# A change to a kernel

A Trainium2 kernel in Tile. Each change is traced through the code before it is run; then its result is given, and at the end why.

## The inputs

From the reference program:

~~~python
D_MODEL = 2048
BATCH = 1
SEQ = 256
DEPTH = 1
FOX_HEADS = 8
FOX_HEAD_DIM = 128
FOX_WIDTH = FOX_HEADS * FOX_HEAD_DIM
ATTN_BLOCK = 128
MLSTM_HEADS = 4
MLSTM_QK_DIM = 128
MLSTM_V_DIM = 256
MLSTM_QK_WIDTH = MLSTM_HEADS * MLSTM_QK_DIM
MLSTM_V_WIDTH = MLSTM_HEADS * MLSTM_V_DIM
MLSTM_CONV = 4
MLSTM_CHUNK = 128
MIX_WIDTH = FOX_WIDTH + MLSTM_V_WIDTH
IN_SPLITS = (FOX_WIDTH, FOX_WIDTH, FOX_WIDTH, FOX_HEADS, MLSTM_QK_WIDTH, MLSTM_QK_WIDTH, MLSTM_V_WIDTH, MLSTM_HEADS, MLSTM_HEADS, MLSTM_V_WIDTH)
IN_WIDTH = 3 * FOX_WIDTH + FOX_HEADS + 2 * MLSTM_QK_WIDTH + 2 * MLSTM_V_WIDTH + 2 * MLSTM_HEADS
PEER_HEADS = 8
PEER_KEY_DIM = 256
PEER_N_KEYS = 128
PEER_TOPK = 16
PEER_N_EXPERTS = PEER_N_KEYS * PEER_N_KEYS
PEER_TOKEN_BLOCK = 128
NORM_EPS = 1e-6
MEM_LEN = 256
RMS_EPS = 1e-6
DN_HEAD_DIM = 128
DN_WIDTH = D_MODEL // 2
DN_HEADS = DN_WIDTH // DN_HEAD_DIM
DN_CONV = 4
DN_CHUNK = 64
RW_HEAD_DIM = 64
RW_WIDTH = D_MODEL - DN_WIDTH
RW_DECAY_LORA = 64
def setup_inputs(seed=0):
    out = dict(first_inputs(seed))
    for name, value in second_inputs(seed + 1).items():
        if name != "x":
            out[name + "_2"] = value
    return out
def setup_inputs(seed=0):
    import zlib
    import numpy as np
    out = dict(_drawn_inputs(seed))
    spreads = {}
    factors = {'mlstm_conv_b': 3.554,
     'mlstm_i_bias': 8.0,
     'mix_norm_w_2': 2.85,
     'dn_norm_w_2': 7.809,
     'rw_w2_2': 8.0,
     'rw_a0_2': 3.142,
     'rw_a2_2': 3.395,
     'rw_k_k_2': 4.561,
     'rw_k_a_2': 3.991,
     'rw_ln_w_2': 21.824,
     'rw_ln_b_2': 23.434,
     'xa_norm_w_2': 8.0,
     'mem_norm_w_2': 8.0,
     'ffn_norm_w_2': 12.386,
     'final_norm_w_2': 21.137}
    for name, (base, spread) in spreads.items():
        noise = np.random.default_rng([zlib.crc32(name.encode()), seed]).standard_normal(out[name].shape)
        drawn = base * np.exp(spread * noise) if base else spread * noise
        out[name] = jnp.asarray(drawn.astype(out[name].dtype))
    for name, factor in factors.items():
        out[name] = (out[name] * factor).astype(out[name].dtype)
    return out
~~~

## The kernel

This version passes the check below. Parts that the changes do not touch are left out, as marked.

~~~python
import itertools
from contextlib import ExitStack
import numpy as np
import concourse.bass as bass
import concourse.tile as tile
from concourse import mybir
from concourse.masks import make_identity
F32 = mybir.dt.float32
F32R = mybir.dt.float32r
U32 = mybir.dt.uint32
AF = mybir.ActivationFunctionType
ALU = mybir.AluOpType
# ... lines 13 to 15 left out
P = 128
T = 256
NB = 2
D = 2048
WT = 1024
KC = D // P
# ... lines 22 to 35 left out
COLS = [
    ("norm1", 16), ("foxn", 8), ("mln", 8), ("norm2", 16), ("mixn", 16), ("xan", 16), ("memn", 16),
    ("ffnn", 16), ("mlcw", 32), ("mlcb", 8), ("dncw", 96), ("mu", 26), ("w0", 8), ("a0", 8), ("kk", 8),
# ... lines 39 to 44 left out
    _o += _w
NCOLS = _o
ROLES = {
    "inv0": (2, ("iXT",)), "inv1": (2, ("iX",)), "inv2": (2, ("iT",)), "inv3": (2, ("iXt",)), "inv4": (2, ("iX6",)),
    "inv5": (2, ("iT6",)),
    "k0": (2, ("AR", "dkT")), "k1": (2, ("tok", "dt2")), "k2": (2, ("pv", "dt1")), "k3": (2, ("pr",)),
    "k4": (2, ("pk", "dAT")), "k5": (2, ("bt", "dQT")), "k6": (2, ("kt", "dkqa")), "k7": (2, ("E1", "dkqb")),
    "d0": (1, ("S", "dq0")), "d1": (1, ("E2", "dq1")), "d2": (1, ("tha", "dq2")),
    "e0": (1, ("kk", "dE")), "e1": (1, ("sq", "dEs")), "e2": (1, ("lw", "dt0")), "e3": (1, ("y", "dkb")),
# ... lines 54 to 60 stand in the diff
    while True:
        try:
            next(steps)
        except StopIteration as e:
            return e.value
def weave(jobs, rate, fill=iter(())):
    live = []
    due = 0.0
    def advance(n):
        for ch in list(live):
            for _ in range(n):
                try:
                    next(ch)
                except StopIteration:
                    live.remove(ch)
                    break
    for job, chain in jobs:
# ... lines 78 to 81 left out
        if chain is not None:
            live.append(chain)
# ... lines 84 to 87 left out
def weave_timed(jobs, fill, lat, step, piece):
# ... lines 89 to 112 left out
    for i, (job, chain) in enumerate(jobs):
        if chain is not None:
            run(fill, 1)
        for _ in (job if i < len(jobs) - 1 else itertools.chain(fill, job)):
            now += step
            advance()
        if chain is not None:
            live.append([now, chain])
    run(fill, 0)
class Net:
    def __init__(self, ctx, tc, a):
        self.tc = tc
# ... lines 125 to 132 stand in the diff
        self.pp = ctx.enter_context(tc.tile_pool(name="psum", bufs=1, space=PSUM))
        self.consts(ctx, tc)
    def nm(self, s):
        self.uid += 1
        return f"{s}_{self.uid}"
    def ct(self, shape, dt=F32, name="c"):
        n = self.nm(name)
        return self.cp.tile(shape, dt, name=n, tag=n, bufs=1)
    def ps(self, tag="B"):
        return self.pp.tile([P, 512], F32, tag=tag, name=self.nm("ps"), bufs={"A": 2, "B": 6}[tag])
# ... lines 143 to 160 left out
    def sel(self, out, in_, pattern, op, fill, base, cm):
        self.nc.gpsimd.affine_select(out=out, in_=in_, pattern=pattern, compare_op=op, fill=fill, base=base,
                                     channel_multiplier=cm)
    def col(self, name, i=0, n=1, p=P):
        o, w = COFF[name]
        return self.cols[:p, o + i:o + i + n]
    def load_x(self, src):
        self.x = []
        for b in range(NB):
            t = self.cp.tile([P, D], F32, tag="X", name=self.nm("x"), bufs=NB)
            self.nc.scalar.dma_start(t, src[b])
            self.x.append(t)
    def xh(self, k):
        return self.XH[:, k, :]
    def xl(self, k):
        return self.XL[:, k, :]
    def load_w(self, src):
# ... lines 178 to 181 left out
        self.keep(nc.scalar.activation(hi, raw, AF.Copy))
# ... lines 183 to 185 left out
    def lin_ws(self, *args, **kw):
        return drain(self.lin_ws_steps(*args, **kw))
    def lin_ws_steps(self, src, XH, XL, n=P, early=None, order=(0, 1)):
        ps = self.ps("A")
        o = ps[:n, :T]
        for i, g in enumerate(order):
            wt = early[g] if early else self.load_w(src[g])
# ... lines 193 to 199 left out
    def mm3(self, o, xh, xl, wh, wl, start, stop):
        nc = self.nc
        nc.tensor.matmul(o, xh, wh, start=start, stop=False)
        nc.tensor.matmul(o, xh, wl, start=False, stop=False)
        nc.tensor.matmul(o, xl, wh, start=False, stop=stop)
    def lin_xs(self, srcs, lhs):
        return drain(self.lin_xs_steps(srcs, lhs))
    def lin_xs_steps(self, srcs, lhs):
        pss = [self.ps() for _ in range(NB)]
        n = len(srcs)
        kt = WT // 512
        for g, src in enumerate(srcs):
            wh, wl = (w.rearrange("p (k n) -> p k n", n=512) for w in self.load_w(src))
            for kk in range(kt):
                xh, xl = lhs(g * kt + kk)
                for b in range(NB):
                    s = slice(b * P, b * P + P)
                    self.mm3(pss[b], xh[:, s], xl[:, s], wh[:, kk], wl[:, kk],
                             g == 0 and kk == 0, g == n - 1 and kk == kt - 1)
                yield
        return pss
# ... lines 221 to 223 left out
    def add_x(self, pss, dt, pool, post=None, r=None):
        nc = self.nc
        for b in range(NB):
            xs = self.x[b][:, dt * 512:dt * 512 + 512]
            if r is None:
                nc.vector.tensor_tensor(xs, pss[b], xs, ALU.add)
            else:
                nc.vector.scalar_tensor_tensor(xs, xs, r[:, b:b + 1], pss[b], ALU.mult, ALU.add)
            if post is not None:
                post(b, dt, pool)
    def stat_and_weigh(self, wrow, again):
        def post(b, dt, pool):
            nc = self.nc
            s = slice(dt * 512, dt * 512 + 512)
            xs = self.x[b][:, s]
            self.stat(b, dt, pool)
            nc.vector.tensor_tensor(xs, xs, wrow[:, s], ALU.mult)
            if again and b == 0:
                self.stat(b, dt, pool, ss=self.ssw)
            elif again:
                nc.vector.tensor_tensor_reduce(self.scratch(pool), xs, xs, 1.0, 0.0, ALU.mult, ALU.add,
                                               self.ssw[:, b, dt:dt + 1])
        return post
    def stat(self, b, dt, pool, x=None, ss=None):
        x = self.x if x is None else x
        ss = self.ss if ss is None else ss
        xb = x[b]
# ... lines 251 to 259 stand in the diff
        ss = self.ss if ss is None else ss
        v = pool.tile([P, NB], F32, tag="var", name=self.nm("var"), bufs=2)
        nc.vector.tensor_reduce(v, ss, AX.X, ALU.add)
        nc.vector.tensor_scalar(v, v, 1.0 / D, EPS, ALU.mult, ALU.add)
        out = pool.tile([P, NB], F32, tag="rstd", name=self.nm("rstd"), bufs=3)
        self.rpow(out, v)
        return out
    def norm_T(self, *args, **kw):
        drain(self.norm_T_steps(*args, **kw))
    def norm_T_steps(self, pool, wname, XH, XL, x=None, ss=None, r=None):
# ... lines 270 to 272 left out
        for c in range(4):
            xn = []
            for b in range(NB):
# ... lines 276 to 279 left out
                else:
                    nc.scalar.activation(t, xb[:, c * 512:c * 512 + 512], AF.Copy, scale=r[:, b:b + 1])
                xn.append(t)
            for q in range(4):
# ... lines 284 to 287 left out
                self.hilo_w(XH(k), XL(k), ps[:, :T], self.col(wname, k))
            yield
    def x_T(self, x, k, wname, hi, lo):
        ps = self.ps()
        for b in range(NB):
            self.nc.tensor.transpose(ps[:, b * P:b * P + P], x[b][:, k * P:k * P + P], self.ident)
        self.hilo_w(hi, lo, ps[:, :T], self.col(wname, k))
    def turn(self, dt, wname):
        for k in range(4 * dt, 4 * dt + 4):
            self.x_T(self.x, k, wname, self.xh(k), self.xl(k))
    def rms_row(self, pool):
        row = pool.tile([P, T], F32, name=self.nm("rrow"), bufs=1)
        self.as_row(row, self.rstd(pool))
        return row
    def as_row(self, out, r):
        ps = self.ps()
        for b in range(NB):
            self.nc.tensor.matmul(ps[:, b * P:b * P + P], r[:, b:b + 1].to_broadcast([P, P]), self.ident, start=True,
                                  stop=True)
        self.nc.vector.tensor_copy(out, ps[:, :T])
# ... lines 308 to 310 left out
    def hilo_w(self, hi, lo, ps, w):
        self.keep(self.nc.scalar.activation(hi, ps, AF.Copy, scale=w))
        self.keep(self.nc.vector.scalar_tensor_tensor(lo, ps, w, hi, ALU.mult, ALU.subtract))
    def hilo(self, hi, lo, src):
        self.nc.scalar.activation(hi, src, AF.Copy)
# ... lines 316 to 325 left out
    def block1(self):
        nc, tc, a = self.nc, self.tc, self.a
        with ExitStack() as ctx:
            bp = ctx.enter_context(tc.tile_pool(name="b1", bufs=1))
            wk = ctx.enter_context(tc.tile_pool(name="b1w", bufs=2))
            def T1(shape, dt=F32, name="t"):
                return bp.tile(shape, dt, name=self.nm(name), tag=self.nm(name), bufs=1)
# ... lines 333 to 339 left out
            early = []
            for dt in range(4):
                for k in range(4 * dt, 4 * dt + 4):
                    self.x_T(self.x, k, "norm1", self.xh(k), self.xl(k))
                if dt % 2:
                    early.append(self.load_w(a["w1s"][0, dt // 2]))
# ... lines 346 to 352 left out
            rc, rrow = self.rstd(wk), T1([P, T], F32, "rrow")
            rch = T1([P, NB], F32, "rch")
            nc.vector.tensor_scalar(rch, rc, 0.5, None, ALU.mult)
            self.as_row(rrow, rc)
            M = T1([P, KC, T], F32, "M")
# ... lines 358 to 364 left out
            def next_ws():
# ... lines 366 to 369 left out
            def lhs(k):
                return self.xh(k), self.xl(k)
# ... lines 372 to 380 left out
            def gates_in():
                psg = yield from self.lin_ws_steps(next_ws(), self.xh, self.xl, n=96, early=early)
                g96 = wk.tile([P, T], F32, tag="cacc", name=self.nm("g96"))[:96]
                nc.vector.tensor_tensor(g96, psg[:96, :T], rrow[:96], ALU.mult)
                nc.scalar.activation(xg, g96[:64], AF.Identity, bias=self.col("gate1", p=64))
                nc.vector.tensor_scalar(irow.rearrange("p b t -> p (b t)"), g96[64:64 + MH],
                                        self.cols[64:64 + MH, COFF["gate1"][0]:COFF["gate1"][0] + 1], None, ALU.add)
            def rows():
                lsg = T1([64, T], F32, "lsg")
                self.logsig(bp, lsg, xg, "1")
# ... lines 391 to 440 left out
            def conv_in(c):
                ps = yield from self.lin_ws_steps(next_ws(), self.xh, self.xl)
                t = wk.tile([P, T], F32, tag="craw", name=self.nm("craw"))
                nc.vector.tensor_tensor(t, ps[:, :T], rrow, ALU.mult)
                acc = wk.tile([P, T], F32, tag="cacc", name=self.nm("cacc"))
                self.conv(acc, t, [cwh[:, j * 8 + c:j * 8 + c + 1] for j in range(4)], cwh[:, 32 + c:33 + c])
                dst = mqk[c // 4][:, c % 4]
                self.silu(wk, dst, acc)
                if c < 4:
                    nc.vector.tensor_scalar(dst, dst, 128.0 ** -0.5, None, ALU.mult)
# ... lines 451 to 453 left out
            def v_in(nt):
                pss = yield from self.lin_xs_steps(xs_tile(nt), lhs)
                for b in range(NB):
                    nc.scalar.activation(vaug[:, b, 2 * nt:2 * nt + 2, :256],
                                         pss[b].rearrange("p (h d) -> p h d", h=2), AF.Copy, scale=rc[:, b:b + 1])
            sgo = T1([P, NB, MH, T], F32, "sgo")
            def o_in(nt):
                pss = yield from self.lin_xs_steps(xs_tile(2 + nt), lhs)
                for b in range(NB):
                    s = sgo[:, b, 2 * nt:2 * nt + 2, :]
                    nc.scalar.activation(s, pss[b].rearrange("p (h d) -> p h d", h=2), AF.Tanh,
                                         scale=rch[:, b:b + 1])
                    nc.vector.tensor_scalar(s, s, 0.5, 0.5, ALU.mult, ALU.add)
            def mlstm():
# ... lines 468 to 518 left out
                for c in range(8):
# ... lines 520 to 524 left out
                    nc.scalar.activation(M[:, 8 + c], ps[:, :T], AF.Copy, scale=self.col("mln", c))
            fv = T1([P, NB, 1024], F32, "fv")
            qk = {}
            def fv_in(nt):
                pss = yield from self.lin_xs_steps(xs_tile(4 + nt), lhs)
                for b in range(NB):
                    nc.scalar.activation(fv[:, b, nt * 512:nt * 512 + 512], pss[b], AF.Copy, scale=rc[:, b:b + 1])
            def qk_in(h):
                psq = yield from self.lin_ws_steps(next_ws(), self.xh, self.xl)
                qT = wk.tile([P, T], F32, tag="fq", name=self.nm("fq"))
                nc.vector.scalar_tensor_tensor(qT, psq[:, :T], 128.0 ** -0.5, rrow, ALU.mult, ALU.mult)
                psk = yield from self.lin_ws_steps(next_ws(), self.xh, self.xl)
                kT = wk.tile([P, T], F32, tag="fk", name=self.nm("fk"))
                nc.vector.tensor_tensor(kT, psk[:, :T], rrow, ALU.mult)
                qk[h] = qT, kT
            jobs = [(gates_in(), rows())] + [(conv_in(c), None) for c in range(8)]
            jobs += [(v_in(0), None), (v_in(1), None), (o_in(0), None), (o_in(1), mlstm()), (fv_in(0), None),
                     (fv_in(1), None)]
            jobs += [(qk_in(h), self.fox_head(wk, h, qk, Fr, fsel, cmask, fv, M)) for h in range(FOXH)]
            jobs.append((self.out_proj_steps(wk, a["wo1"], M, xv, (1,)), None))
            weave_timed(jobs, iter(()), 1.2, 1.31, 0.3)
            self.out_proj(wk, a["wo1"], M, None, (0,))
    def out_proj(self, *args):
        drain(self.out_proj_steps(*args))
    def out_proj_steps(self, pool, w, M, xsrc, halves=(1, 0), r=None, turn=None):
        if xsrc is not None:
            self.load_x(xsrc)
        for half in halves:
            for q in range(4):
                s = slice(8 * half + 2 * q, 8 * half + 2 * q + 2)
                self.hilo(self.XH[:, s], self.XL[:, s], M[:, s])
            last = None
            for dt in (2, 3, 0, 1):
                pss = yield from self.lin_xs_steps([w[dt, 4 * half + g] for g in range(4)],
                                                   lambda k: (self.xh(8 * half + k), self.xl(8 * half + k)))
                if turn and half == 0 and last is not None:
                    self.turn(last, turn)
                last = dt
                self.add_x(pss, dt, pool, self.stat if half == 0 else None, r if half else None)
            if turn and half == 0:
                self.turn(last, turn)
    def conv(self, acc, ps, w, bias):
        nc = self.nc
        if bias is None:
            nc.scalar.activation(acc, ps[:, :T], AF.Copy, scale=w[3])
        else:
            nc.scalar.activation(acc, ps[:, :T], AF.Identity, scale=w[3], bias=bias)
        for s in range(1, 4):
            nc.vector.scalar_tensor_tensor(acc[:, s:], ps[:, :T - s], w[3 - s], acc[:, s:], ALU.mult, ALU.add)
# ... lines 574 to 577 left out
    def fox_head(self, wk, h, qk, Fr, fsel, cmask, fv, M):
# ... lines 579 to 581 left out
        ps = self.ps()
# ... lines 583 to 623 left out
        nc.scalar.activation(M[:, h], psT[:, :T], AF.Copy, scale=self.col("foxn", h))
    def peer(self):
        nc, tc, a = self.nc, self.tc, self.a
        with ExitStack() as ctx:
            bp = ctx.enter_context(tc.tile_pool(name="pe", bufs=1))
            wk = ctx.enter_context(tc.tile_pool(name="pew", bufs=2))
            dp = self.dp
            def T1(shape, dt=F32, name="t"):
                return bp.tile(shape, dt, name=self.nm(name), tag=self.nm(name), bufs=1)
# ... lines 633 to 637 left out
            self.norm_T(wk, "norm2", self.xh, self.xl)
# ... lines 639 to 641 left out
            def wq_in(h):
                ssb = wk.tile([P, NB, 2, P], F32, tag="ssb", name=self.nm("ssb"))
                qs = []
                for p_ in range(2):
                    ps = yield from self.lin_ws_steps(a["pwq"][2 * h + p_], self.xh, self.xl)
                    q = wk.tile([P, T], F32, tag="pq", name=self.nm("pq"), bufs=3)
                    nc.scalar.copy(q, ps[:, :T])
                    qs.append(q)
                pss = self.ps()
                for b in range(NB):
                    for p_ in range(2):
                        i = b * 2 + p_
                        nc.tensor.matmul(pss[:, i * P:i * P + P], qs[p_][:, b * P:b * P + P], keysT[:, p_, :],
                                         start=True, stop=True)
                nc.scalar.copy(ssb.rearrange("p b c n -> p (b c n)"), pss)
                scores[h] = ssb
            def topk(h):
                ssb = scores[h]
                for b in range(NB):
                    st = wk.tile([P, 2, TOPK], F32, tag="st", name=self.nm("st"))
                    it = wk.tile([P, 2, TOPK], U32, tag="it", name=self.nm("it"))
                    for p_ in range(2):
                        self.top16(wk, st[:, p_], it[:, p_], ssb[:, b, p_], P)
                        yield
                    itf = wk.tile([P, 2, TOPK], F32, tag="itf", name=self.nm("itf"))
                    nc.vector.tensor_copy(itf, it)
                    cand = wk.tile([P, TOPK, TOPK], F32, tag="cand", name=self.nm("cand"))
                    nc.vector.tensor_tensor(cand, st[:, 0].unsqueeze(2).to_broadcast([P, TOPK, TOPK]),
                                            st[:, 1].unsqueeze(1).to_broadcast([P, TOPK, TOPK]), ALU.add)
                    yield
                    pos = wk.tile([P, TOPK], U32, tag="pos", name=self.nm("pos"))
                    self.top16(wk, gt[b][:, h], pos, cand.rearrange("p a b -> p (a b)"), 256)
                    yield
                    ab = wk.tile([P, 2, TOPK], U32, tag="ab", name=self.nm("ab"))
                    nc.vector.tensor_scalar(ab[:, 0], pos, 4, None, ALU.logical_shift_right)
                    nc.vector.tensor_scalar(ab[:, 1], pos, 15, None, ALU.bitwise_and)
                    abf = wk.tile([P, 2, TOPK], F32, tag="abf", name=self.nm("abf"))
                    nc.vector.tensor_copy(abf, ab)
                    eq = wk.tile([P, 2, TOPK, TOPK], F32, tag="eq", name=self.nm("eq"), bufs=1)
                    nc.vector.tensor_tensor(
                        eq.rearrange("p w k n -> p (w k) n"),
                        abf.rearrange("p w k -> p (w k)").unsqueeze(2).to_broadcast([P, 2 * TOPK, TOPK]),
                        iota[:, :TOPK].unsqueeze(1).to_broadcast([P, 2 * TOPK, TOPK]), ALU.is_equal)
                    yield
                    for w in range(2):
                        nc.gpsimd.tensor_tensor(eq[:, w], eq[:, w],
                                                itf[:, w].unsqueeze(1).to_broadcast([P, TOPK, TOPK]), ALU.mult)
                    yield
                    for w in range(2):
                        nc.vector.tensor_reduce(ij[w][b][:, h], eq[:, w], AX.X, ALU.add)
            def pre_steps(j, tag, bufs):
                ps = yield from self.lin_ws_steps(a["pu"][j], self.xh, self.xl)
                t = wk.tile([P, T], F32, tag=tag, name=self.nm("act"), bufs=bufs)
                nc.scalar.activation(t, ps[:, :T], AF.Gelu)
                return t
            ahead = []
            def ahead_in():
                for j in range(NACT + 16):
                    t = yield from pre_steps(j, *(("act", NACT) if j < NACT else ("ah", 16) if j < NACT + 8 else
                                                  ("al", 16)))
                    ahead.append(t)
# ... lines 703 to 709 stand in the diff
            gT = T1([P, T], F32, "gT")
            def one_hots():
                for b in range(NB):
                    g = gt[b]
                    mx = wk.tile([P, PH, 1], F32, tag="gmx", name=self.nm("gmx"))
                    nc.vector.tensor_reduce(mx, g, AX.X, ALU.max)
                    nc.vector.tensor_sub(g, g, mx.to_broadcast([P, PH, TOPK]))
                    nc.scalar.activation(g, g, AF.Exp)
# ... lines 718 to 722 left out
                for src, dst in ((ij[0], iT), (ij[1], jT), (gt, gT)):
# ... lines 724 to 726 left out
                    nc.vector.tensor_copy(dst, ps[:, :T])
                shape = [P, 4, P]
                io4 = iota.unsqueeze(1).to_broadcast(shape)
                for tb in range(16):
                    stg = wk.tile([P, P, 16], F32, tag="G", name=self.nm("stg"), bufs=2)
                    for q in range(4):
# ... lines 733 to 736 left out
                        oi = wk.tile(shape, F32, tag="scr", name=self.nm("oi"), bufs=4)
# ... lines 738 to 741 left out
                        for r in range(4):
                            nc.scalar.activation(og[:, r], oj[:, r], AF.Copy, scale=gT[:, t0 + r:t0 + r + 1])
# ... lines 744 to 750 left out
            weave([((), one_hots()), (early, None)], 1.0)
            gtile = [None]
            wrow = []
            def act(j):
                if j == P - 8:
                    wrow.append(wk.tile([P, D], F32, tag="G", name=self.nm("wrow"), bufs=2))
                    nc.scalar.dma_start(wrow[0], a["fnw"].partition_broadcast(P))
                if j % 8 == 0:
                    gtile[0] = wk.tile([P, 16, 8, 16], F32, tag="G", name=self.nm("G"), bufs=2)
                    nc.gpsimd.dma_start(gtile[0].rearrange("p b j t -> p b (j t)"), Gd[j // 8])
                t = ahead[j] if j < len(ahead) else drain(pre_steps(j, "act", NACT))
                t3 = t.rearrange("p (b t) -> p b t", b=16)
# ... lines 763 to 769 stand in the diff
        nc.vector.max_index(idx[:, :8], vals[:, :8], src)
        rest = pool.tile([P, 256], F32, tag="rest", name=self.nm("rest"))
# ... lines 772 to 778 stand in the diff
                t = act(g * jg + jj)
                hi = pool.tile([P, T], F32R, tag="ah", name=self.nm("ah"), bufs=bufs)
                lo = pool.tile([P, T], F32R, tag="al", name=self.nm("al"), bufs=bufs)
                self.hilo(hi, lo, t)
# ... lines 783 to 789 stand in the diff
        ss = self.ct([P, NB, 4], name="mss")
        mv = a["mem"].rearrange("(b p) d -> p b d", p=P)
        for b in range(NB):
            t = wk.tile([P, D], F32, tag="G", name=self.nm("m"), bufs=2)
            nc.scalar.dma_start(t, mv[:, b, :])
            m.append(t)
            for dt in range(4):
                self.stat(b, dt, wk, m, ss)
        H = [wk.tile([P, T], F32R, tag="ah", name=self.nm("mh"), bufs=16) for _ in range(KC)]
        L = [wk.tile([P, T], F32R, tag="al", name=self.nm("ml"), bufs=16) for _ in range(KC)]
# ... lines 800 to 804 left out
        rrow = wk.tile([P, T], F32, tag="rrow", name=self.nm("mr"), bufs=1)
        self.as_row(rrow, r)
        yield
        for h in range(XAH):
            ps = yield from self.lin_ws_steps(a["xk"][h], lambda k: H[k], lambda k: L[k])
            t = wk.tile([P, T], F32, tag="pq", name=self.nm("mk"), bufs=3)
            nc.vector.tensor_tensor(t, ps[:, :T], rrow, ALU.mult)
            nc.gpsimd.dma_start(self.kvd[:, 0, h * T:h * T + T], t)
        pss = yield from self.lin_xs_steps([a["xv"][g] for g in range(8)], lambda k: (H[k], L[k]))
        for b in range(NB):
            t = wk.tile([P, 512], F32, tag="ssb", name=self.nm("mv"))
            nc.scalar.activation(t, pss[b], AF.Copy, scale=r[:, b:b + 1])
            nc.gpsimd.dma_start(self.kvd[:, 1, b * 512:b * 512 + 512], t)
    def block2(self):
        nc, tc, a = self.nc, self.tc, self.a
        with ExitStack() as ctx:
            bp = ctx.enter_context(tc.tile_pool(name="b2", bufs=1))
            wk = ctx.enter_context(tc.tile_pool(name="b2w", bufs=2))
# ... lines 823 to 830 stand in the diff
            nc.vector.tensor_reduce(v.rearrange("p a b -> p (a b)"), self.ss2, AX.X, ALU.add)
            nc.vector.tensor_scalar(v, v, 1.0 / D, None, ALU.mult)
            nc.vector.tensor_scalar(v[:, 0], v[:, 0], EPS, None, ALU.add)
# ... lines 834 to 841 stand in the diff
                tris = T1([P, P], F32, "tris")
                self.sel(tris, self.ones, [[1, P]], ALU.is_gt, 0.0, 0, -1)
                self.lvm = {}
                def fold(m, name):
                    f = T1([P, 32], F32, name)
                    nc.vector.tensor_reduce(f, m.rearrange("p (q n) -> p n q", q=4), AX.X, ALU.add)
                    return f
                mk = self.role(wk, "th", (P, T))
# ... lines 850 to 875 left out
                dcw = T1([P, 96], F32, "dcw")
                nc.vector.tensor_scalar(dcw, self.col("dncw", 0, 96), 0.5, None, ALU.mult)
                pre = T1([P, 58], F32, "pre")
                nc.vector.tensor_scalar(pre[:, 0:26], self.col("mu", 0, 26), -1.0, 1.0, ALU.mult, ALU.add)
                nc.vector.tensor_scalar(pre[:, 26:34], self.col("w0", 0, 8), 0.5, None, ALU.mult)
                nc.vector.tensor_scalar(pre[:, 34:42], self.col("a0", 0, 8), 0.5, None, ALU.mult)
                nc.vector.tensor_scalar(pre[:, 42:50], self.col("ka", 0, 8), 0.5, None, ALU.mult)
                nc.vector.tensor_scalar(pre[:, 50:58], self.col("ka", 0, 8), -0.5, 1.0, ALU.mult, ALU.add)
                self.pre = pre
            ws = [0]
            def next_ws():
                ws[0] += 1
                return a["w2s"][ws[0] - 1]
            pw = T1([64, T], F32, "pw")
# ... lines 890 to 901 stand in the diff
            rwt, dnt = {}, {}
            def next_z(n=[0]):
                n[0] += 1
                return a["w2s"][2 + 3 * RWP + 1 + 3 * DNH + n[0] - 1]
            def rw_in(c):
                lora, g2 = self.role(wk, "lw", (64, 2, P)), self.role(wk, "g2", (P, P))
                nc.scalar.dma_start(lora, a["lora"][c])
                nc.scalar.dma_start(g2, a["g2"][c])
                rwt[c] = [lora, g2]
# ... lines 911 to 917 stand in the diff
                for i in range(3):
                    t = self.role(wk, f"dq{i}", (P, 2, T))
                    for h in range(2):
# ... lines 921 to 948 stand in the diff
            self.logsig(bp, t, gr, "2")
            ea = T1([DNH, 1], F32, "ea")
            nc.scalar.activation(ea, self.col("dnal", p=DNH), AF.Exp)
            nc.vector.tensor_scalar(t, t, ea, None, ALU.mult)
            rows = T1([P, NB, P], F32, "rows")
            nc.gpsimd.memset(rows, 0.0)
            gc = rows[:DNH]
            for b in range(NB):
                nc.vector.tensor_tensor_scan(gc[:, b], self.ones[:DNH], t[:, b * P:b * P + P], 0.0, ALU.mult, ALU.add)
            rb = rows[32:32 + DNH].rearrange("p b t -> p (b t)")
            nc.scalar.activation(rb, psg[32:32 + DNH, :T], AF.Tanh, scale=0.5)
            nc.vector.tensor_scalar(rb, rb, 0.5, 0.5, ALU.mult, ALU.add)
            for b in range(NB):
                nc.vector.tensor_scalar(rows[64:64 + DNH, b], gc[:, b], gc[:, b, P - 1:], -1.0, ALU.subtract, ALU.mult)
            pst = self.ps()
            for b in range(NB):
                nc.tensor.transpose(pst[:, b * P:b * P + P], rows[:, b], self.ident)
            ptv = pst[:, :T].rearrange("p (b n) -> p b n", b=NB)
            gcc = T1([P, NB, DNH], F32, "gcc")
            btc = T1([P, NB, DNH], F32, "btc")
            egc = T1([P, NB, DNH], F32, "egc")
            ekd = T1([P, NB, DNH], F32, "ekd")
            nc.vector.tensor_copy(gcc, ptv[:, :, :DNH])
            nc.vector.tensor_copy(btc, ptv[:, :, 32:32 + DNH])
# ... lines 973 to 982 stand in the diff
    def invert(self, wk, A, sign):
        nc = self.nc
        N = 4
        Q = 32
        quads = [slice(i * Q, i * Q + Q) for i in range(4)]
        XT = self.role(wk, "iXT", (P, N, P))
        nc.gpsimd.memset(XT, 0.0)
        Xt = self.role(wk, "iXt", (P, N, Q))
# ... lines 991 to 995 left out
        for b in (2, 4, 8, 16, 32):
            X = self.role(wk, "iX", (P, N, Q))
# ... lines 998 to 1003 left out
            Tt = self.role(wk, "iT", (P, N, Q))
# ... lines 1005 to 1026 left out
        X6 = self.role(wk, "iX6", (64, N, 64))
# ... lines 1028 to 1033 left out
        ps = self.ps()
# ... lines 1035 to 1039 left out
        Tt = self.role(wk, "iT", (P, N, Q))
# ... lines 1041 to 1043 left out
        ps = self.ps()
# ... lines 1045 to 1051 left out
        nc.scalar.activation(X6[quads[1], :, :Q], p3[quads[1]], AF.Copy, scale=-sign)
# ... lines 1053 to 1055 left out
        ps = self.ps()
# ... lines 1057 to 1059 left out
        T6 = self.role(wk, "iT6", (P, N, 64))
        nc.scalar.copy(T6[64:], ps[64:, :N * 64].rearrange("p (s n) -> p s n", s=N))
        yield
        ps = self.ps()
# ... lines 1064 to 1069 left out
    def rwkv_chain(self, wk, c, rwt, pw, pa, sg, M):
        nc = self.nc
        def W(name, shape=(P, T)):
            return self.role(wk, name, shape)
        lora, g2, pr, pk, pv = rwt[c]
        yield
        ps = self.ps()
        nc.tensor.matmul(ps[:, :T], lora[:, 0], pw, start=True, stop=True)
        th = W("th")
        nc.scalar.activation(th, ps[:, :T], AF.Tanh, scale=0.5, bias=self.pre[:, 26 + c:27 + c])
# ... lines 1080 to 1083 left out
        cm = W("cm", (P, 3, NB))
        SL = S[:, :, P:].rearrange("p b o -> p (b o)")
        nc.vector.tensor_scalar(cm[:, 0], SL, -0.5 * LW_K, None, ALU.mult)
        nc.vector.tensor_scalar(cm[:, 1], SL, 0.5 * LW_K, None, ALU.mult)
        E1 = W("E1", (P, NB, P + 1))
        E2 = W("E2", (P, NB, P))
        for b in range(NB):
            nc.scalar.activation(E1[:, b], S[:, b], AF.Exp, scale=LW_K, bias=cm[:, 0, b:b + 1])
            nc.scalar.activation(E2[:, b], S[:, b, 1:], AF.Exp, scale=-LW_K, bias=cm[:, 1, b:b + 1])
        esc = W("esc", (P, 1))
        nc.vector.tensor_tensor(esc, cm[:, 1, 0:1], cm[:, 1, 1:2], ALU.add)
        nc.scalar.activation(esc, esc, AF.Exp)
        yield
        ps = self.ps()
        nc.tensor.matmul(ps[:, :T], lora[:, 1], pa, start=True, stop=True)
        tha = W("tha")
        nc.scalar.activation(tha, ps[:, :T], AF.Tanh, scale=0.5, bias=self.pre[:, 34 + c:35 + c])
        sq = W("sq")
        nc.scalar.activation(sq, pk, AF.Square, scale=self.col("kk", c))
        yield
        ps = self.ps()
# ... lines 1105 to 1107 left out
        nk = W("nk", (P, 2, 4))
        nc.vector.tensor_scalar(nk[:, 0], ps[:, :4], 1e-24, None, ALU.max)
        self.rpow(nk[:, 1], nk[:, 0])
        yield 2
        ps = self.ps()
        for b in range(NB):
            nc.tensor.transpose(ps[:2, b * P:b * P + P], nk[:, 1, 2 * b:2 * b + 2], self.ident)
        nr = W("nr", (2, T))
        nc.vector.tensor_copy(nr, ps[:2, :T])
        yield
        ps = self.ps()
        nc.tensor.matmul(ps[:, :T], self.sel2, nr, start=True, stop=True)
        kk = W("kk")
        nc.vector.scalar_tensor_tensor(kk, pk, self.col("kk", c), ps[:, :T], ALU.mult, ALU.mult)
# ... lines 1122 to 1128 left out
        nc.vector.tensor_scalar(tha, tha, self.pre[:, 42 + c:43 + c], self.pre[:, 50 + c:51 + c], ALU.mult, ALU.add)
# ... lines 1130 to 1132 left out
        nc.vector.scalar_tensor_tensor(rkr, pr, self.col("rk", c), tha, ALU.mult, ALU.mult)
        yield
        ps = self.ps()
# ... lines 1136 to 1155 left out
        for b in range(NB):
# ... lines 1157 to 1184 left out
            if b == 0:
# ... lines 1186 to 1190 left out
                nc.vector.scalar_tensor_tensor(S1, ps[:, :P], esc, self.blk, ALU.mult, ALU.mult)
        y4 = y.rearrange("p b (h n) -> p (b h) n", h=2)
        gn = W("gn", (P, 4, 4))
        nc.vector.tensor_reduce(gn[:, 0], y4, AX.X, ALU.add)
        nc.vector.tensor_scalar(gn[:, 0], gn[:, 0], 1.0 / 64, None, ALU.mult)
        nc.vector.tensor_tensor(y4, y4, gn[:, 0].unsqueeze(2).to_broadcast([P, 4, 64]), ALU.subtract)
        y2 = W("y2", (P, 4, 64))
        nc.scalar.activation(y2, y4, AF.Square)
        nc.vector.tensor_reduce(gn[:, 1], y2, AX.X, ALU.add)
        nc.vector.tensor_scalar(gn[:, 2], gn[:, 1], 1.0 / 64, 64e-5, ALU.mult, ALU.add)
        self.rpow(gn[:, 3], gn[:, 2])
        nc.vector.tensor_tensor(y4, y4, gn[:, 3].unsqueeze(2).to_broadcast([P, 4, 64]), ALU.mult)
        yield 5
        ps = self.ps()
# ... lines 1205 to 1207 left out
        nc.scalar.activation(o, ps[:, :T], AF.Identity, scale=self.col("lnw", c), bias=self.col("lnb", c))
        yield
        ps = self.ps()
# ... lines 1211 to 1214 left out
        ps = self.ps()
        nc.tensor.matmul(ps[:, :T], g2, sg, start=True, stop=True)
        nc.vector.tensor_tensor(M[:, 8 + c], ps[:, :T], o, ALU.mult)
    def dn_chain(self, wk, c, dnt, tris, M):
# ... lines 1219 to 1221 left out
        def W(name, shape=(P, T)):
            return self.role(wk, name, shape)
# ... lines 1224 to 1242 left out
        for i in (1, 0, 2):
# ... lines 1244 to 1251 left out
            if i < 2:
                sq = W("dsq", (P, 4, P))
                nc.scalar.activation(sq, p4, AF.Square)
                st = W("dst", (P, 2, 4))
# ... lines 1256 to 1339 left out
        st = W("dst", (P, 2, 4))
# ... lines 1341 to 1345 left out
        for h in range(2):
# ... lines 1347 to 1350 left out
            nc.vector.scalar_tensor_tensor(M[:, 2 * c + h], ps[:, :T], self.col("dnn"), M[:, 2 * c + h], ALU.mult,
                                           ALU.mult)
    def cross(self):
        nc, tc, a = self.nc, self.tc, self.a
        with ExitStack() as ctx:
            bp = ctx.enter_context(tc.tile_pool(name="xa", bufs=1))
            wk = ctx.enter_context(tc.tile_pool(name="xaw", bufs=2))
            kv = bp.tile([P, 2, 1024], F32, name="kv")
# ... lines 1359 to 1361 left out
            OH = bp.tile([P, XAH, T], F32R, name="OH")
            OL = bp.tile([P, XAH, T], F32R, name="OL")
            q, rrow = [], []
            def q_in(h):
                ps = yield from self.lin_ws_steps(a["xq"][h], self.xh, self.xl, order=(1, 0))
                if not rrow:
                    rrow.append(self.rms_row(bp))
                t = wk.tile([P, T], F32, tag="xq", name=self.nm("xq"))
                nc.vector.scalar_tensor_tensor(t, ps[:, :T], 128.0 ** -0.5, rrow[0], ALU.mult, ALU.mult)
                q.append(t)
# ... lines 1372 to 1405 left out
            weave([(q_in(h), head(h)) for h in range(XAH)] + [(itertools.islice(o, XAH - 1), None) for o in outs[:2]],
                  1)
            for dt in range(4):
                pss = drain(outs[dt])
                if dt:
                    self.turn(dt - 1, "ffnn")
                self.add_x(pss, dt, wk, self.stat)
            self.turn(3, "ffnn")
    def ffn(self):
        nc, tc, a = self.nc, self.tc, self.a
        with ExitStack() as ctx:
            wk = ctx.enter_context(tc.tile_pool(name="ff", bufs=2))
            rrow = []
            wrow = wk.tile([P, D], F32, name="wrow2", bufs=1)
            nc.scalar.dma_start(wrow, a["fnw2"].partition_broadcast(P))
            def act(j):
                ps = self.lin_ws(a["f1"][j], self.xh, self.xl)
                if not rrow:
                    rrow.append(self.rms_row(wk))
                r = wk.tile([P, T], F32, tag="fr", name=self.nm("fr"))
                nc.vector.scalar_tensor_tensor(r, ps[:, :T], 0.0, rrow[0], ALU.max, ALU.mult)
# ... lines 1427 to 1429 left out
            self.uv(wk, FFN // P, FJG, 24, lambda g, dt, s: a["f2"][g, dt, s], act,
                    self.stat_and_weigh(wrow, False))
    def final(self, out):
        nc, tc = self.nc, self.tc
        with tc.tile_pool(name="fin", bufs=2) as fp:
            r = self.rstd(fp)
            ov = out.rearrange("(b p) d -> p b d", p=P)
            for b in range(NB):
                for dt in range(4):
                    s = slice(dt * 512, dt * 512 + 512)
                    xs = self.x[b][:, s]
                    if b == 0:
                        nc.vector.tensor_scalar(xs, xs, r[:, b:b + 1], None, ALU.mult)
                        nc.sync.dma_start(ov[:, b, s], xs)
# ... lines 1444 to 1450 stand in the diff
        if "b1" not in stages:
            n.load_x(a["x"].rearrange("(b p) d -> b p d", p=P))
            with tc.tile_pool(name="dbg", bufs=2) as wk:
                post = n.stat
                if stages[0] in ("b2", "final"):
                    wrow = wk.tile([P, D], F32, name="wrowd")
                    tc.nc.scalar.dma_start(wrow, a["fnw" if stages[0] == "b2" else "fnw2"].partition_broadcast(P))
                    post = n.stat_and_weigh(wrow, True)
                for b in range(NB):
                    for dt in range(4):
                        post(b, dt, wk)
                if stages[0] in TURNS:
                    for dt in range(4):
                        n.turn(dt, TURNS[stages[0]])
# ... lines 1465 to 1468 left out
        if "b2" in stages:
# ... lines 1470 to 1472 left out
        if "ffn" in stages:
            n.ffn()
# ... lines 1475 to 1488 left out
def layout(i):
# ... lines 1490 to 1494 left out
    a["mem"] = np.ascontiguousarray(i["mem_2"][0])
# ... lines 1496 to 1518 left out
    parts.append(np.concatenate([ga, z(D, 24), gb, z(D, 88)], 1))
    for c in range(DNH // 2):
        parts += [m[:, c * 256:c * 256 + 256] for m in (dq, dk, dv)]
    parts.append(dz)
# ... lines 1523 to 1541 left out
    c["mixn"], c["xan"] = cc(i["mix_norm_w_2"][0]), cc(i["xa_norm_w_2"][0])
    c["memn"], c["ffnn"] = cc(i["mem_norm_w_2"][0]), cc(i["ffn_norm_w_2"][0])
    c["mlcw"], c["mlcb"] = cc(i["mlstm_conv_w"][0].reshape(-1)), cc(i["mlstm_conv_b"][0])
    c["dncw"] = cc(i["dn_conv_w_2"][0].reshape(-1))
    c["mu"] = cc(i["rw_mu_2"][0])
# ... lines 1547 to 1571 left out
~~~

## The check

Each version is built for the chip and then run in the instruction-level simulator with its race detector on. The run must end, and the outputs must be finite and agree with the reference within bounds. A version can fail by a data race, a semaphore race, a deadlock, NaN or inf, wrong values, a read of memory that it has not written, or a refusal by the build. The simulator fills memory that was never written with NaN and refuses most reads of bytes that still belong to an earlier tile. Tile gives a tile its slot at its first write; tiles of one tag take their slots in the order in which the code first writes them, while other ready work may be reordered; a deadlock over slots is found when the kernel is built.

## Change 1, to the kernel above

~~~diff
--- before.py
+++ after.py
@@ -54,7 +54,7 @@
     "e4": (1, ("o", "do")), "e5": (1, ("y2", "dsq")), "e6": (1, ("th", "dbd")),
     "f0": (2, ("rkr", "cacc")), "f1": (2, ("silu",)), "f2": (2, ("U", "drhs")), "f3": (2, ("SA", "dvn")),
     "f4": (1, ("S1", "dS1")), "f5": (2, ("g2", "dkd")), "f6": (1, ("zh", "dks")),
-    "h0": (2, ("cm", "dst")), "h1": (2, ("esc",)), "h2": (2, ("nk",)), "h3": (1, ("nr",)), "h4": (2, ("gn",)),
+    "g0": (1, ("lr",)), "h0": (2, ("cm", "dst")), "h1": (2, ("esc",)), "h2": (2, ("nk",)), "h3": (1, ("nr",)), "h4": (2, ("gn",)),
 }
 ROLE = {n: (t, b) for t, (b, ns) in ROLES.items() for n in ns}
 def drain(steps):
@@ -125,8 +125,6 @@
         self.nc = tc.nc
         self.a = a
         self.uid = 0
-        self.nscr = 0
-        self.scr = None
         self.ordered = False
         self.cp = ctx.enter_context(tc.tile_pool(name="const", bufs=1))
         self.wp = ctx.enter_context(tc.tile_pool(name="wts", bufs=2))
@@ -251,9 +249,6 @@
         j = self.scratch(pool)
         return self.nc.scalar.activation(j, xb[:, dt * 512:dt * 512 + 512], AF.Square, accum_out=ss[:, b, dt:dt + 1])
     def scratch(self, pool):
-        if self.scr:
-            self.nscr += 1
-            return self.scr[self.nscr % len(self.scr)]
         return pool.tile([P, 512], F32, tag="scr", name=self.nm("scr"), bufs=4)
     def rstd(self, pool, ss=None):
         nc = self.nc
@@ -703,7 +698,7 @@
             mem, early = self.memory_steps(wk), ahead_in()
             jobs = []
             for h in range(PH):
-                jobs += [(wq_in(h), topk(h)), (itertools.islice(mem, 6), None), (itertools.islice(early, 4), None)]
+                jobs += [(wq_in(h), topk(h)), (itertools.islice(mem, 8 * min(h, 1)), None), (itertools.islice(early, 4), None)]
             weave(jobs + [(mem, None)], 0.5, early)
             iT = T1([P, T], F32, "iT")
             jT = T1([P, T], F32, "jT")
@@ -763,7 +758,7 @@
                 nc.vector.tensor_tensor(t3, t3, gtile[0][:, :, j % 8, :], ALU.mult)
                 return t
             self.uv(wk, P, PJG, 16, lambda g, dt, s: a["pv"][g, dt, s], act,
-                    lambda *args: self.stat_and_weigh(wrow[0], True)(*args))
+                    lambda *args: self.stat_and_weigh(wrow[0], True)(*args), "mixn")
     def top16(self, pool, vals, idx, src, n):
         nc = self.nc
         nc.vector.max(vals[:, :8], src)
@@ -772,7 +767,7 @@
         nc.vector.match_replace(rest[:, :n], vals[:, :8], src, -3e38)
         nc.vector.max(vals[:, 8:], rest[:, :n])
         nc.vector.max_index(idx[:, 8:], vals[:, 8:], rest[:, :n])
-    def uv(self, pool, nj, jg, bufs, vsrc, act, post):
+    def uv(self, pool, nj, jg, bufs, vsrc, act, post, turn=None):
         for g in range(nj // jg):
             hs = []
             for jj in range(jg):
@@ -783,7 +778,12 @@
                 hs.append((hi, lo))
             for dt in range(4):
                 pss = self.lin_xs([vsrc(g, dt, s) for s in range(jg // 2)], lambda k: hs[k])
-                self.add_x(pss, dt, pool, post if g == nj // jg - 1 else None)
+                last = g == nj // jg - 1
+                if last and turn and dt:
+                    self.turn(dt - 1, turn)
+                self.add_x(pss, dt, pool, post if last else None)
+        if turn:
+            self.turn(3, turn)
     def memory_steps(self, wk):
         nc, a = self.nc, self.a
         m = []
@@ -823,8 +823,6 @@
             def T1(shape, dt=F32, name="t"):
                 return bp.tile(shape, dt, name=self.nm(name), tag=self.nm(name), bufs=1)
             M = T1([P, KC, T], F32, "M2")
-            Mf = M.rearrange("p k t -> p (k t)")
-            self.scr = [Mf[:, 512 * i:512 * i + 512] for i in range(4)]
             hd = self.dp.tile([NB, P, D], F32, name="hd")
             v = T1([P, 2, NB], F32, "v")
             rr = T1([P, 2, NB], F32, "rr")
@@ -834,8 +832,6 @@
             nc.vector.scalar_tensor_tensor(v[:, 1], v[:, 0], EPS, v[:, 1], ALU.mult, ALU.add)
             after = self.rpow(rr.rearrange("p a b -> p (a b)"), v.rearrange("p a b -> p (a b)"))
             r1, r12 = rr[:, 0], rr[:, 1]
-            self.norm_T(wk, "mixn", self.xh, self.xl, r=r12)
-            self.scr = None
             for b in range(NB):
                 nc.sync.dma_start(hd[b], self.x[b])
             with tc.issue_after(after.ins):
@@ -890,12 +886,14 @@
             pa = T1([64, T], F32, "pa")
             sg = T1([P, T], F32, "sg")
             ps = self.lin_ws(next_ws(), self.xh, self.xl)
+            rrow = self.rrow = T1([P, T], F32, "rrow")
+            self.as_row(rrow, r12)
             tmp = self.role(wk, "th", (P, T))
-            self.shift_mix(tmp, ps, 24)
+            self.shift_mix(wk, tmp, ps, 24)
             nc.scalar.activation(pw, tmp[:64], AF.Tanh)
             nc.vector.tensor_copy(pa, tmp[64:])
             ps = self.lin_ws(next_ws(), self.xh, self.xl)
-            self.shift_mix(sg, ps, 25)
+            self.shift_mix(wk, sg, ps, 25)
             nc.scalar.activation(sg, sg, AF.Tanh, scale=0.5)
             nc.vector.tensor_scalar(sg, sg, 0.5, 0.5, ALU.mult, ALU.add)
             jobs = []
@@ -911,7 +909,7 @@
                 for i, n in enumerate(("pr", "pk", "pv")):
                     ps = yield from self.lin_ws_steps(next_ws(), self.xh, self.xl)
                     t = self.role(wk, n, (P, T))
-                    self.shift_mix(t, ps, 8 * i + c)
+                    self.shift_mix(wk, t, ps, 8 * i + c)
                     rwt[c].append(t)
             def dn_in(c):
                 dnt[c] = []
@@ -921,28 +919,29 @@
                         ch = 8 * i + 2 * c + h
                         ps = yield from self.lin_ws_steps(next_ws(), self.xh, self.xl)
                         acc = self.role(wk, "cacc", (P, T))
-                        self.conv(acc, ps, [dcw[:, j * 24 + ch:j * 24 + ch + 1] for j in range(4)], None)
+                        self.conv(acc, self.rowed(wk, ps), [dcw[:, j * 24 + ch:j * 24 + ch + 1] for j in range(4)], None)
                         self.silu(wk, t[:, h], acc)
                     dnt[c].append(t)
             def fill():
                 for c in range(DNH):
                     ps = yield from self.lin_ws_steps(next_z(), self.xh, self.xl)
                     t = self.role(wk, "zh", (P, T))
-                    nc.scalar.activation(t, ps[:, :T], AF.Copy, scale=0.5)
+                    nc.vector.scalar_tensor_tensor(t, ps[:, :T], 0.5, rrow, ALU.mult, ALU.mult)
                     self.silu(wk, M[:, c], t)
             for c in range(RWP):
                 jobs.append((rw_in(c), self.rwkv_chain(wk, c, rwt, pw, pa, sg, M)))
-            jobs.append((self.dn_gates(bp, next_ws), None))
+            jobs.append((self.dn_gates(bp, wk, next_ws), None))
             for c in range(DNH // 2):
                 jobs.append((dn_in(c), self.dn_chain(wk, c, dnt, tris, M)))
             jobs.append((self.out_proj_steps(wk, a["wo2"], M, hd, (1,), r1), None))
             weave_timed(jobs, fill(), 1.2, 1.31, 0.3)
             self.out_proj(wk, a["wo2"], M, None, (0,), None, "xan")
-    def dn_gates(self, bp, next_ws):
+    def dn_gates(self, bp, wk, next_ws):
             nc = self.nc
             def T1(shape, dt=F32, name="t"):
                 return bp.tile(shape, dt, name=self.nm(name), tag=self.nm(name), bufs=1)
             psg = yield from self.lin_ws_steps(next_ws(), self.xh, self.xl, n=64)
+            psg = self.rowed(wk, psg, 64)
             gr = T1([DNH, T], F32, "gr")
             t = T1([DNH, T], F32, "grt")
             nc.vector.tensor_scalar(gr, psg[:DNH, :T], self.col("dndt", p=DNH), -1.0, ALU.add, ALU.mult)
@@ -973,10 +972,15 @@
             nc.scalar.activation(egc, ptv[:, :, :DNH], AF.Exp)
             nc.scalar.activation(ekd, ptv[:, :, 64:64 + DNH], AF.Exp)
             self.dn = (gc, gcc, btc, egc, ekd)
-    def shift_mix(self, out, ps, c):
+    def shift_mix(self, wk, out, ps, c):
         nc = self.nc
-        nc.scalar.activation(out, ps[:, :T], AF.Copy, scale=self.pre[:, c:c + 1])
-        nc.vector.scalar_tensor_tensor(out[:, 1:], ps[:, :T - 1], self.col("mu", c), out[:, 1:], ALU.mult, ALU.add)
+        p = self.rowed(wk, ps)
+        nc.scalar.activation(out, p, AF.Copy, scale=self.pre[:, c:c + 1])
+        nc.vector.scalar_tensor_tensor(out[:, 1:], p[:, :T - 1], self.col("mu", c), out[:, 1:], ALU.mult, ALU.add)
+    def rowed(self, wk, ps, n=P):
+        p = self.role(wk, "lr", (P, T))
+        self.nc.vector.tensor_tensor(p[:n], ps[:n, :T], self.rrow[:n], ALU.mult)
+        return p
     def role(self, wk, name, shape):
         tag, bufs = ROLE[name]
         return wk.tile(list(shape), F32, tag=tag, name=self.nm(name), bufs=bufs)
@@ -1444,7 +1448,7 @@
                     else:
                         nc.scalar.activation(xs, xs, AF.Copy, scale=r[:, b:b + 1])
                         nc.scalar.dma_start(ov[:, b, s], xs)
-TURNS = {"ffn": "ffnn"}
+TURNS = {"ffn": "ffnn", "b2": "mixn"}
 def net(tc, a, out, stages=("b1", "mem", "peer", "b2", "xa", "ffn", "final")):
     with ExitStack() as ctx:
         n = Net(ctx, tc, a)
~~~

### Trace

1. The hunks, in order.
- a. `ROLES` gains tag `g0`, name `lr`, 1 buffer.
- b. `nscr` and `scr` are removed from the constructor.
- c. `scratch` always returns a `scr` tile [128, 512], bufs 4.
- d. In `peer`, the `mem` slice per head goes from 6 to `8 * min(h, 1)`.
- e. `peer` passes `"mixn"` as `turn` to `uv`.
- f, g. `uv` calls `self.turn(dt - 1)` in the last group and `self.turn(3)` at the end; this touches PSUM tag B, `XH`, `XL`, `self.x`.
- h, i. `block2` drops the `Mf` scratch views and `norm_T(wk, "mixn", ..., r=r12)`.
- j. New `rrow` [128, 256] in pool `b2`, filled by `as_row(rrow, r12)` through a tag B PSUM tile.
- k. `shift_mix` calls pass `wk`.
- l. `dn_in` convolves `rowed(wk, ps)`; `fill` scales by `rrow` on VectorE; `dn_gates` uses `rowed(wk, psg, 64)`.
- m. `shift_mix` reads the SBUF tile `p`; `rowed` is new.
- n. `TURNS` gains `"b2"`, used only when `"b1" not in stages`.

2. Is the arithmetic kept? Before, `XH/XL` held x·r12[token]·mixn[k], transposed. Now `turn` writes x·mixn[k] through `hilo_w`, and r12 is applied after the projection, per column. The factor is per token, so it commutes with the contraction over k. It must come before any mixing of tokens: `rowed` precedes the shift in `shift_mix` and the taps in `conv`. Every consumer of `lin_ws` in `block2` is covered: `pw/pa`, `sg`, `rw_in`, `dn_in`, `fill`, `dn_gates`. `out_proj_steps` overwrites `XH/XL` from `M` and needs no factor. The values agree up to rounding.

3. Does `turn` see the finished x? In the last group: dt=0: `lin_xs`, no turn, `add_x(0)` with post, which multiplies x by `wrow`. dt=1: `lin_xs`, `turn(0)` reads columns 0..511, already added and weighed, then `add_x(1)`. dt=3: `turn(2)`, `add_x(3)`, after the loop `turn(3)`. All 16 k are written from weighed x, the same x that `norm_T` read earlier.

4. Is `XH/XL` overwritten while `peer` still needs it? The last readers are `pre_steps` through `act(j)`. All `act` calls of the last group come in the `jj` loop, before the `dt` loop; `lin_xs` reads `hs`, not `XH`. The write in `turn` follows the last read in program order, and Tile tracks that write-after-read. `ffn` calls `uv` with `turn=None`, so its behaviour is unchanged.

5. PSUM tag B, 6 slots. At dt=1 of the last group: `pss` takes 2 tiles, `turn(0)` takes 4, total 6. The `pss` tiles are released by `add_x` on VectorE, written after the turn. At dt=2 the new `pss` needs two free slots, which can be those of dt=1's `pss`, freed by `add_x(1)`, whose inputs do not depend on later tiles. The turn tiles are freed by `hilo_w` at once. No cycle forms. Each `x_T` tile is read by ScalarE for `hi`, then by VectorE for `lo`, which reads `hi` and so comes after it; the bank is not shared at the same time.

6. The removed scratch. Between the setting of `self.scr` and its reset stand only the `hd` line, the `v`/`rr` lines and `norm_T`. Lines 270 to 272 and 276 to 279 of `norm_T_steps` are left out, so a use of `self.scr` there is not shown; the diff removes every printed reference. With the block go the waits of `norm_T` on `rr`; the new reader of `r12`, `as_row`, gets its own dependency. `M` is written by `fill` and the chains before `hilo` reads it.

7. `as_row(rrow, r12)`: `r12 = rr[:, 1]` is [128, 2]; `r[:, b:b + 1].to_broadcast([P, P])` is the stationary operand in SBUF, each matmul has `start=True, stop=True` into columns b·128..b·128+127, so nothing accumulates. The copy fills all 256 columns before the first `rowed`. One tag A tile is live meanwhile, with a second free.

8. Operand legality in `rowed`: one PSUM input `ps[:n, :T]` and one SBUF input `self.rrow[:n]`, output SBUF, all from partition 0. The Trainium skill, PSUM — Partial Sum Buffer, allows a VectorE instruction one tensor input from PSUM; that is met, also in `fill`. In `shift_mix`, `p[:, :T - 1]`, `out[:, 1:]` and `col("mu", c)` all start at partition 0. In `dn_gates`, `gr` reads `psg[:DNH]` with `col("dndt", p=DNH)`, both at partition 0. `rb` is a ScalarE activation with the single input `psg[32:40]` and an immediate scale; its output is at partition 32. The Trainium skill, VectorE: DVE Perf Modes, names the same-start check for VectorE instructions with several SBUF inputs; none here differ.

9. Unwritten bytes. `rowed(wk, psg, 64)` writes partitions 0..63 of `lr`; reads are partitions 0..7 and 32..39. Later lines use `ptv`, not `psg`. With n=128 all of `p` is written before `conv` or the shift reads it.

10. Tag `g0` has one slot: can it deadlock? In `shift_mix`, `rowed` writes `lr`, and both readers follow with no `yield`. The output tiles `pr/pk/pv` (2 slots each) get their slot at the activation, after `lr` is taken. For c=2, `pr` waits for the release by chain 0, whose instructions do not use `lr`. They needed to precede this write in the passing version too, and the `yield` count of `rw_in` is unchanged. The next `lr` writer waits only for readers written before it. `fill` does not use `lr`. In `dn_gates` no `yield` follows `rowed`, so both readers come before the next allocation. In `dn_in`, `cacc` shares `f0` with `rkr`; its first write stays at the same place in the order. No cycle appears.

11. h=0 gives `islice(mem, 0)`, an empty job; h=1..7 allow up to 8 each, at most 56 steps, against at most 48 before; `(mem, None)` drains whatever is left. Shared tags include `ah`, `al` (16 each), `pq`, `ssb` and `G`. `H` and `L` take all 16 slots, and `early` reaches `ah` only at j ≥ NACT. `early` advances 4 steps per head as before; `mem` starts one head later and is ahead from h=3 (24 against 24, then 32 against 30), so it finishes sooner and frees `ah/al` sooner. A `ssb` tile from `mem` waits for the last read of an earlier `ssb` tile by a `topk` chain; at rate 0.5 chains advance with job steps. NACT, the steps in `lin_ws_steps` and part of `weave` are left out, so the exact interleave cannot be run.

12. Space. `b2` gains `rrow`, 1024 bytes per partition, and `b2w` gains `g0`, 1024 bytes. The `Mf` views suggest a tight block; the total cannot be formed from the printed lines. No `scr` tag enters `b2w` through the printed code: `out_proj` with `self.stat` used it already after the reset.

13. Weighing. No printed line gives a certain fault. Possible ones are SBUF space from 2 KiB more in `block2`, then a slot cycle from the new `mem` pacing. The riskiest new access is the partly written `lr` tile in `dn_gates`, closed by `p[:n]` with n=64 covering `psg[32:32 + DNH]`. The forecast is a pass.

Verdict before the run: it passes the check (chance of passing: 66 in 100).

### Result

The version passed the check.

## Why change 1 passed

A near version read memory that it had not written, or went out of bounds:

~~~text
RuntimeError: Attempt to read data for psum tensor ps_4544_25587 (id: 769) accessed memory that's potentially conflicting with
  - ps_4508_25399 (line 140, 
~~~

From that version to this one:

~~~diff
--- before.py
+++ after.py
@@ -942,5 +942,5 @@
                 return bp.tile(shape, dt, name=self.nm(name), tag=self.nm(name), bufs=1)
             psg = yield from self.lin_ws_steps(next_ws(), self.xh, self.xl, n=64)
-            psg = self.rowed(wk, psg)
+            psg = self.rowed(wk, psg, 64)
             gr = T1([DNH, T], F32, "gr")
             t = T1([DNH, T], F32, "grt")
@@ -978,7 +978,7 @@
         nc.scalar.activation(out, p, AF.Copy, scale=self.pre[:, c:c + 1])
         nc.vector.scalar_tensor_tensor(out[:, 1:], p[:, :T - 1], self.col("mu", c), out[:, 1:], ALU.mult, ALU.add)
-    def rowed(self, wk, ps):
+    def rowed(self, wk, ps, n=P):
         p = self.role(wk, "lr", (P, T))
-        self.nc.vector.tensor_tensor(p, ps[:, :T], self.rrow, ALU.mult)
+        self.nc.vector.tensor_tensor(p[:n], ps[:n, :T], self.rrow[:n], ALU.mult)
         return p
     def role(self, wk, name, shape):
~~~

The most fragile place is the new PSUM read in `rowed` when it is called from `dn_gates`. There `lin_ws_steps(..., n=64)` takes a [128, 512] tag A tile but writes only `o = ps[:n, :T]`, partitions 0..63. Partitions 64..127 of that bank are not written under this tile's name.

The near version read `ps[:, :T]`, all 128 partitions. The message reports a read of psum tensor `ps_4544_25587` that "accessed memory that's potentially conflicting with" `ps_4508_25399`. The printed part does not name the instruction, but the two versions differ only in the partitions that `rowed` touches when `dn_gates` calls it, so the read is this `tensor_tensor`; the other tile is likely an earlier holder of one of the two tag A slots. The rule comes from the check: the simulator refuses most reads of bytes that still belong to an earlier tile.

This version passes the count through, `self.rowed(wk, psg, 64)`, and reads `ps[:n, :T]`, exactly the written partitions. The later reads `psg[:DNH, :T]` and `psg[32:32 + DNH, :T]` fall within the written part of `lr`. The other calls of `rowed` follow a projection with `n=P`, so the default is safe. The kernel before the change was protected because `dn_gates` read only those two slices of PSUM. Behaviour on the chip: not run.

The trace in hindsight. Steps 8 and 9 come nearest: they quote `ps[:n, :T]` and trace the `lr` tile with n=64, but no step compares the PSUM read with the partitions that the n=64 projection writes. Step 13 named the partly written `lr` tile as the riskiest access, while the near failure is on the PSUM side. Step 11 is false in "ahead from h=3 (24 against 24": at h=3 the counts are equal, 8·3 against 6·4; the lead starts at h=4, 32 against 30. The ranges `psg[32:40]` in step 8 and "0..7 and 32..39" in step 9 take `DNH` as 8; its definition in the kernel is left out, but `DN_HEADS` in the reference program comes to 8. Steps 6, 11 and 12 rested on left-out lines; the pass settles them for the check: the 2048 added bytes fit and no slot cycle forms.

To carry over. When a new helper reads a PSUM tile for several callers, compare its partition range with what each caller's matmul wrote; a caller with `n` below 128 needs the read kept within the partitions that its matmul wrote.
